# A change to a kernel

A Trainium2 kernel in raw Bass. Each change is traced through the code before it is run; then its result is given, and at the end why.

## The inputs

From the reference program:

~~~python
D_MODEL = 1024
BATCH = 1
SEQ = 512
DEPTH = 2
N_MIXERS = 2
N_POOL_LAYERS = (DEPTH + N_MIXERS - 1) // N_MIXERS
N_MLA_LAYERS = DEPTH // N_MIXERS
EXPAND = 2
POOL_WIDTH = EXPAND * D_MODEL
POOL_WINDOWS = (2, 4, 8, 16)
N_POOL_GROUPS = len(POOL_WINDOWS)
POOL_GROUP = POOL_WIDTH // N_POOL_GROUPS
N_HEADS = 16
QK_NOPE_DIM = 128
QK_ROPE_DIM = 64
QK_HEAD_DIM = QK_NOPE_DIM + QK_ROPE_DIM
V_HEAD_DIM = 128
Q_LORA_RANK = 384
KV_LORA_RANK = 256
MLA_WIDTH = N_HEADS * V_HEAD_DIM
MLA_IN_WIDTH = Q_LORA_RANK + KV_LORA_RANK + QK_ROPE_DIM + MLA_WIDTH
ROPE_THETA = 10000.0
Q_BLOCK = 128
EPS = 1e-6
DEPTH_2 = 1
CHUNK = 64
SGU_CHUNK = 128
HEAD_DIM = 64
D_ATTN = D_MODEL // 2
N_ATTN_HEADS = D_ATTN // HEAD_DIM
D_SGU = D_MODEL // 2
SGU_GROUP_DIM = 64
N_SGU_GROUPS = D_SGU // SGU_GROUP_DIM
D_MIX = D_ATTN + D_SGU
D_IN = 3 * D_ATTN + N_ATTN_HEADS + 2 * D_SGU
D_FF = -(-8 * D_MODEL // (3 * 256)) * 256
_drawn_inputs = setup_inputs
def setup_inputs(seed=0):
    out = dict(first_inputs(seed))
    for name, value in second_inputs(seed + 1).items():
        if name != "x":
            out[name + "_2"] = value
    return out
def setup_inputs(seed=0):
    import zlib
    import numpy as np
    out = dict(_drawn_inputs(seed))
    spreads = {}
    factors = {'pool_norm': 3.101,
     'pool_scale': 4.881,
     'mla_norm': 8.0,
     'mla_q_norm': 8.0,
     'mla_kv_norm': 8.0,
     'sgu_ln_g_2': 5.489,
     'sgu_ln_b_2': 32.084}
    for name, (base, spread) in spreads.items():
        noise = np.random.default_rng([zlib.crc32(name.encode()), seed]).standard_normal(out[name].shape)
        drawn = base * np.exp(spread * noise) if base else spread * noise
        out[name] = __import__('jax').numpy.asarray(drawn.astype(out[name].dtype))
    for name, factor in factors.items():
        out[name] = (out[name] * factor).astype(out[name].dtype)
    return out
~~~

## The kernel

This version passes the check below. Parts that the changes do not touch are left out, as marked.

~~~python
from contextlib import ExitStack
import numpy as np
import concourse.bass as bass
from concourse import mybir
P = 128
S = 512
NB = S // P
D = 1024
DC = D // P
POOL_W = 2048
WINDOWS = (2, 4, 8, 16)
PAD = max(WINDOWS)
PC = POOL_W // P
PG = PC // len(WINDOWS)
POOL_ORDER = [PG * (len(WINDOWS) - 1 - n % len(WINDOWS)) + n // len(WINDOWS) for n in range(PC)]
HEADS, NOPE, ROPE, VD = 16, 128, 64, 128
HALF = ROPE // 2
QC, KC = 384 // P, 256 // P
LC = QC + KC
MLA_SCALE = float(NOPE + ROPE) ** -0.5
GH = P // HALF
GROUPS = HEADS // GH
FOX_HEADS, FOX_D = 8, 64
# ... lines 24 to 33 left out
ZN = PC - 3
# ... lines 35 to 46 left out
COLUMNS = {name: sum(n for _, n in COLUMN_SIZES[:i]) for i, (name, _) in enumerate(COLUMN_SIZES)}
N_COLUMNS = sum(n for _, n in COLUMN_SIZES)
TILE_SIZES = (("pool_u", PC), ("pool_z", PC), ("pool_group", PC * PG // 8), ("pool_out", PC), ("mla_in", LC + 1 + ZN + 1),
              ("heads", 5 * GROUPS - 1), ("mla_late", PC - ZN), ("mla_out", PC), ("mix_qk", 9), ("mix_v", 4), ("mix_z", 8),
              ("mix_out", DC), ("ffn_up", 2 * FC), ("ffn_down", FC))
TILE = {name: sum(n for _, n in TILE_SIZES[:i]) for i, (name, _) in enumerate(TILE_SIZES)}
N_TILES = sum(n for _, n in TILE_SIZES)
RING = 4
RAW = 2
HALF_D = D // 2
AHEAD = RING - 1
GROUP_TILES = ((("k", 0), ("rope", 0), ("rope", 1)), (("k", 1), ("q", 0), ("q", 1)), (("k", 2), ("q", 2)),
               (("k", 3), ("q", 3)), tuple(("v", b) for b in range(NB)))
UNITS = [(kind, g, j) for g in range(GROUPS) for tile in GROUP_TILES for kind, j in tile]
UNIT = {u: i for i, u in enumerate(UNITS)}
# ... lines 62 to 67 stand in the diff
        if (kind, j) in tile:
            before = tile[:tile.index((kind, j))]
            return i, 0 if kind == "v" else sum(CHUNKS_OF[k] for k, _ in before)
EARLY = LC + 1 + ZN - 3
def group_tile(g, i):
    return TILE["mla_in"] + EARLY if (g, i) == (0, 0) else TILE["heads"] - 1 + len(GROUP_TILES) * g + i
def sweep(engine, n, tail=0, first=0):
    turn_1, turns = max(1, -(-first // RING)), (n - tail) // RING
    done = min(turn_1 * RING, n)
    for unit in range(first, done):
        yield 0, unit
    if turns > turn_1 + 1:
        with engine.Fori(turn_1, turns) as turn:
            for j in range(RING):
                yield turn, j
        done = turns * RING
    for unit in range(done, n):
        yield 0, unit
def starts(turn, j, n):
    return isinstance(turn, int) and j < n
class NormSemaphores:
    def __init__(self, sem, stage, before, chunks, common):
        self.before, self.chunks = before, chunks
        self.mean, self.prepared, self.inv, self.xg_hi, self.xg_lo = common
        self.x_ready = sem(f"{stage}_x_ready") if stage != "pool" else None
        self.squared = sem(f"{stage}_squared")
        self.summed = sem(f"{stage}_summed")
class HeadSemaphores:
    def __init__(self, sem, kind):
        self.scores = sem(f"{kind}_scores")
        self.peaks = sem(f"{kind}_peaks")
# ... lines 99 to 104 left out
def build(nc, x_in, stream, columns, counts_in, positions, rows_in, w_s, spill, xg_spill, out):
# ... lines 106 to 110 left out
    with ctx:
        def sem(name):
            return ctx.enter_context(nc.semaphore(name))
# ... lines 114 to 120 left out
        def plain(ap):
            return ap.bitcast(f32)
# ... lines 123 to 156 left out
        y_hi = place(48, "y_hi", [P, PC, S], f32r)
        y_lo = place(16, "y_lo", [P, PC, S], f32r)
# ... lines 159 to 161 left out
        cos, sin = place(154.5, "cos", [P, S]), place(156.5, "sin", [P, S])
# ... lines 163 to 175 left out
        turned_1, turned_2 = place(72, "turned_1", [P, S]), place(74, "turned_2", [P, S])
        rope_t, rope_2 = place(143, "rope_t", [P, S]), place(108, "rope_2", [P, S])
        turned_hi, turned_lo = (place(145 + 4 * i, f"turned_hl_{i}", [P, 2, S], f32r) for i in range(2))
# ... lines 179 to 207 left out
        bank = [ctx.enter_context(nc.psum_tensor(f"bank{b}", [P, S], f32)) for b in range(8)]
# ... lines 209 to 218 left out
        norm = {n: NormSemaphores(sem, n, before, DC * i, common)
                for i, (n, before) in enumerate((("pool", 0), ("mla", 1), ("mix", 2), ("ffn", 4)))}
# ... lines 221 to 227 left out
        y_hi_done, y_lo_done = sem("y_hi_done"), sem("y_lo_done")
        chunk_done = sem("chunk_done")
        pos_in, angle_ready, table_done = sem("pos_in"), sem("angle_ready"), sem("table_done")
        mla_evac, lat_squared, lat_summed = sem("mla_evac"), sem("lat_squared"), sem("lat_summed")
        lat_mean, lat_prepared, lat_inv = sem("lat_mean"), sem("lat_prepared"), sem("lat_inv")
        lat_ready, lat_hi_done, lat_lo_done = sem("lat_ready"), sem("lat_hi_done"), sem("lat_lo_done")
        rope_k_summed = sem("rope_k_summed")
        rope_k_ready, rope_k_hi_done, rope_k_lo_done = sem("rope_k_ready"), sem("rope_k_hi_done"), sem("rope_k_lo_done")
        mz_silu = sem("mz_silu")
        x_spilled, x_back = sem("x_spilled"), sem("x_back")
# ... lines 238 to 244 stand in the diff
        inv_t_sum, inv_t_ready = sem("inv_t_sum"), sem("inv_t_ready")
        v_summed, fv_hi_done, fv_lo_done = sem("v_summed"), sem("fv_hi_done"), sem("fv_lo_done")
        f_summed, gate_abs_ready, gate_log, log_f_ready = sem("f_summed"), sem("gate_abs_ready"), sem("gate_log"), sem("log_f_ready")
        c_summed, c_hi_done, c_ready = sem("c_summed"), sem("c_hi_done"), sem("c_ready")
        head_stacked = [sem(f"head_stacked_{i}") for i in range(2)]
# ... lines 250 to 264 left out
        def unit_tile(u):
            return group_tile(u[1], unit_place(u[0], u[2])[0])
        def ends_tile(u):
            return GROUP_TILES[unit_place(u[0], u[2])[0]][-1] == (u[0], u[2])
        def wait_unit(engine, u):
            if ends_tile(u):
                engine.wait_ge(tile_used, unit_tile(u) + 1)
            else:
                engine.wait_ge(unit_done, sum(not ends_tile(o) for o in UNITS[:UNIT[u] + 1]))
        def by_scalar(u):
            return u[0] == "rope" and u[1] > 0 and u[2] == 1
        def evacuated(u):
            return sum(not by_scalar(o) for o in UNITS[:UNIT[u] + 1])
        def hi_units(u):
            return sum(o[0] != "rope" for o in UNITS[:UNIT[u] + 1])
# ... lines 280 to 286 left out
        def _(sp):
# ... lines 288 to 291 left out
            def load(turn, j):
                if not starts(turn, j, RAW):
                    sp.wait_ge(tile_lo, turn * RING + (j - RAW + 1))
                    sp.dma_start(raw[:, j % RAW, :], stream[turn * RING + j]).then_inc(tile_loaded[j % RAW], 16)
            def rope_rows(g, part, halves):
                if part == 0:
                    sp.wait_ge(turned_hi_done, 2 * g + 2)
                else:
                    sp.wait_ge(turned_lo_done, 2 * g + 2)
                for i in halves:
                    source, at = (turned_hi, turned_lo)[part], HALF * (2 * part + i)
                    for h in range(GH):
                        sp.dma_start(plain(rope_q[at:at + HALF, g % 2, h, :]),
                                     plain(source[HALF * h:HALF * h + HALF, i, :])).then_inc(rope_q_in, 16)
            def reload(i):
                first, n = ZX_AT.index((i, 0)), ZX_PARTS[i][1]
# ... lines 308 to 320 stand in the diff
            for i in range(3):
                reload(i)
            load(0, TILE["heads"] + 5 * GROUPS + 1)
            sp.wait_ge(tile_used, group_tile(GROUPS - 1, GH) + 1)
            reload(3)
            def stack_head(h):
                pair, rows, slot = h // 2, slice(FOX_D * (h % 2), FOX_D * (h % 2 + 1)), plain(stacked[:, h % 2])
# ... lines 328 to 333 left out
                for at, which, source in ((0, 0, fq_hi), (FOX_D, 0, fq_lo), (0, 1, fq_hi), (0, 2, fk_hi), (FOX_D, 2, fk_hi),
                                          (0, 3, fk_lo)):
                    sp.dma_start(slot[at:at + FOX_D, which, :], plain(source[rows, pair, :])).then_inc(head_stacked[h % 2], 16)
                for at, which, part in ((FOX_D, 1, 0), (FOX_D + 2, 3, 2)):
                    sp.dma_start(slot[at:at + 2, which, :], plain(c_parts[h:h + 1, part:part + 2, :])).then_inc(head_stacked[h % 2], 16)
            for turn, j in sweep(sp, TILE["mix_z"] + 3, first=TILE["heads"] + 5 * GROUPS + 2):
                load(turn, j)
            for h in range(FOX_HEADS):
                load(0, TILE["mix_z"] + 3 + h)
                stack_head(h)
            load(0, TILE["mix_z"] + 3 + FOX_HEADS)
            sp.wait_ge(fox.scores, 3 * FOX_HEADS)
            sp.dma_start(x[:], spill).then_inc(x_back, 16)
            for turn, j in sweep(sp, N_TILES, first=TILE["mix_z"] + 4 + FOX_HEADS):
                load(turn, j)
# ... lines 349 to 352 left out
        def _(pool):
# ... lines 354 to 360 left out
                               pattern=[[-1, P]], channel_multiplier=1).then_inc(patterns, 1)
            pool.affine_select(out=upper[:], in_=upper[:], compare_op=ALU.is_ge, fill=0.0, base=0,
                               pattern=[[1, P]], channel_multiplier=-1).then_inc(patterns, 1)
            def low_tiles(n, first=0):
                for turn, j in sweep(pool, n, first=first):
# ... lines 366 to 374 stand in the diff
                for k in chunks:
                    pool.wait_ge(y_hi_done, PC + k + 1)
                    pool.tensor_tensor(y_lo[:, k, :], z[:, k, :], plain(y_hi[:, k, :]), ALU.subtract).then_inc(y_lo_done, 1)
            for step, blocks in enumerate(((0, 1), (2, 3), (0, 1), (2, 3))):
                n = TILE["mix_z"] + 8 + min(step, 2)
                if n > first:
                    low_tiles(n, first=first)
                    first = n
                for b in blocks:
                    if step < 2:
# ... lines 385 to 389 left out
                        pool.tensor_tensor(zv[:, b, :], zv[:, b, :], ln_b[:], ALU.add).then_inc(zvn_ready, 1)
                    else:
                        pool.wait_ge(zvn_hi_done, b + 1)
                        pool.tensor_tensor(zvn_lo[:, b, :], zv[:, b, :], plain(zvn_hi[:, b, :]), ALU.subtract).then_inc(zvn_lo_done, 1)
            low_tiles(N_TILES, first=first)
        @block.scalar
        def _(act):
            own = [0]
            def settle(instruction):
                own[0] += 1
                instruction.then_inc(asteps, 1)
                act.wait_ge(asteps, own[0])
            def split_tile(stage, turn, j):
# ... lines 403 to 409 left out
            def norm_in_chunk(n, k, xg, sq, sqsum, gain):
                act.wait_ge(n.x_ready, k + 1)
# ... lines 412 to 415 left out
            def norm_root(n):
                act.wait_ge(n.prepared, n.before + 1)
# ... lines 418 to 441 left out
            for n in range(PC):
                split_tile("pool_z", 0, n)
                if n in (6, 9):
                    i = (n - 6) // 3
                    act.wait_ge(angle_ready, i + 1)
                    act.activation((sin, cos)[i][:], reduced[:], ACT.Sin).then_inc(table_done, 1)
# ... lines 448 to 456 left out
            def y_high(k, before=0):
                act.wait_ge(mla.out if before else y_ready, k + 1)
                act.activation(y_hi[:, k, :], z[:, k, :], ACT.Copy).then_inc(y_hi_done, 1)
            def out_stage(stage, norm_chunk, first=0):
                for k in range(first, PC):
                    split_tile(stage, 0, k)
# ... lines 463 to 472 left out
            out_stage("pool_out", lambda k: norm_in_chunk(norm["mla"], k, mla_xg_hi, mla_sq, mla_sqsum, lambda c: col("mla_norm", c)))
            def unit_high(u):
# ... lines 475 to 480 left out
                act.activation(target[:, j, :], bank[UNIT_BANK[UNIT[u]]][:], ACT.Copy).then_inc(unit_hi, 1)
            def prepare_tile(g, i):
                for n, (kind, k) in enumerate(GROUP_TILES[i]):
                    if kind != "rope":
                        unit_high((kind, g, k))
                    elif by_scalar((kind, g, k)):
                        wait_unit(act, (kind, g, k))
# ... lines 488 to 494 stand in the diff
            def prepare(g, j):
                for i in (j,) if j < GH - 1 else (j, GH):
                    prepare_tile(g, i)
            def turn_split(g):
                act.wait_ge(turned, 2 * g + 2)
                if g:
                    act.wait_ge(rope_q_in, 256 * g)
                for i, t in enumerate((turned_1, turned_2)):
                    act.activation(turned_hi[:, i, :], t[:], ACT.Copy).then_inc(turned_hi_done, 1)
            act.dma_start(spill, x[:]).then_inc(x_spilled, 16)
            for u in range(LC + 1 + ZN):
# ... lines 506 to 508 left out
                if u == 0:
                    norm_root(norm["mla"])
                if u == 1:
                    act.wait_ge(norm["mla"].xg_lo, norm["mla"].chunks + DC)
                    for i, part in enumerate((mla_xg_hi, mla_xg_lo)):
                        act.dma_start(xg_spill[:, :, i, :], plain(part[:])).then_inc(zx_spilled, 16)
                if 1 <= u <= LC:
                    act.wait_ge(mla_evac, u)
                    act.activation(lat_sq[:, u - 1, :], lat[:, u - 1, :], ACT.Square).then_inc(lat_squared, 1)
                if u == LC + 1:
# ... lines 519 to 527 left out
                if u > LC + 1:
                    n = u - LC - 2
                    act.wait_ge(mla_evac, LC + 1 + n + 1)
# ... lines 531 to 533 left out
            act.wait_ge(mla_evac, LC + 1 + ZN)
            act.activation(z[:, ZN - 1, :], z[:, ZN - 1, :], ACT.Silu).then_inc(mz_silu, 1)
            def exps(s, h, target):
                for b in range(NB):
                    act.wait_ge(s.peaks, 3 * h + SCORE_BANK[b] + 1)
# ... lines 539 to 544 left out
            def normalise_last(h, target, before=0):
                b = NB - 1
                act.wait_ge(sum_inverted, before + h + 1)
# ... lines 548 to 558 left out
            exps(mla, 0, prob)
            normalise_last(0, prob)
            prepare_tile(0, GH)
            for h in range(HEADS):
                g, j = h // GH + 1, h % GH
                transposed_high(mla, h, prob_t_hi)
                if h + 1 < HEADS:
# ... lines 566 to 573 stand in the diff
                else:
                    split_tile("mla_out", 0, 0)
                if h > 12:
                    n = h - 13 + ZN
                    act.wait_ge(mla_evac, LC + 1 + n + 1)
# ... lines 579 to 585 stand in the diff
            for k in range(14, PC):
                y_high(k, PC)
            n = norm["mix"]
            def mix_norm_chunk(k):
                act.wait_ge(n.x_ready, k + 1)
# ... lines 591 to 596 left out
            out_stage("mla_out", mix_norm_chunk, first=1)
# ... lines 598 to 601 left out
            for u in range(9):
                split_tile("mix_qk", 0, u)
                if u == 0:
                    act.wait_ge(n.prepared, n.before + 1)
                    act.activation(inv_1[:], mean_sq[:], ACT.Sqrt).then_inc(n.inv, 1)
                    act.wait_ge(n.prepared, n.before + 2)
                    act.activation(inv[:], mean_sq[:], ACT.Sqrt).then_inc(n.inv, 1)
                elif u != 5:
# ... lines 610 to 738 left out
        def _(dve):
            own = [0]
            def settle(instruction):
                own[0] += 1
                instruction.then_inc(steps, 1)
                dve.wait_ge(steps, own[0])
            def low_chunk(n, k, xg_hi, xg_lo, gain):
                dve.wait_ge(n.xg_hi, n.chunks + k + 1)
                dve.scalar_tensor_tensor(xg_lo[:, k, :], x[:, k, :], gain(k), plain(xg_hi[:, k, :]),
                                         ALU.mult, ALU.subtract).then_inc(n.xg_lo, 1)
            def sum_chunk(n, k, pairs):
                if k:
# ... lines 751 to 753 left out
                    for total, square in pairs:
                        dve.tensor_tensor(total, total, square(k), ALU.add).then_inc(n.summed, 1)
            def norm_chunk(n, k, xg_hi, xg_lo, gain, pairs):
                low_chunk(n, k, xg_hi, xg_lo, gain)
                sum_chunk(n, k, pairs)
            def norm_mean(n, b, source_scale=1.0 / D):
                dve.wait_ge(n.mean, n.before + 1)
                settle(dve.tensor_scalar(mean_sq[:], b[:], source_scale, EPS, ALU.mult, ALU.add))
# ... lines 762 to 768 stand in the diff
                    if k < DC:
                        take_bank(stage, n, k)
                    if k:
                        norm_chunk(n, k - 1, xg_hi, xg_lo, gain, [(sqsum[:], lambda c: sq[:, c % 2, :])])
            def rope_angles(i):
                if i == 0:
                    dve.wait_ge(pos_in, 16)
                    settle(dve.tensor_copy(angle[:], pos_i[:]))
                    settle(dve.tensor_scalar(angle[:], angle[:], col("inv_freq"), None, ALU.mult))
                settle(dve.tensor_scalar(turns_of[:], angle[:], 1.0 / TWO_PI, (0.0, 0.25)[i], ALU.mult, ALU.add))
                settle(dve.tensor_scalar(turns_of[:], turns_of[:], ROUNDER, None, ALU.add))
                settle(dve.tensor_scalar(turns_of[:], turns_of[:], ROUNDER, None, ALU.subtract))
                if i:
                    dve.wait_ge(table_done, 1)
                settle(dve.scalar_tensor_tensor(reduced[:], turns_of[:], -TWO_PI_PARTS[0], angle[:], ALU.mult, ALU.add))
                for part in TWO_PI_PARTS[1:]:
                    settle(dve.scalar_tensor_tensor(reduced[:], turns_of[:], -part, reduced[:], ALU.mult, ALU.add))
                if i:
                    settle(dve.tensor_scalar(reduced[:], reduced[:], TWO_PI / 4, None, ALU.add))
# ... lines 788 to 790 left out
            for i in range(2):
                dve.tensor_tensor(fold[:, ROPE * i:ROPE * (i + 1)], ident[:, 0:ROPE], ident[:, ROPE:P], ALU.add).then_inc(made, 1)
# ... lines 793 to 804 left out
            dve.wait_ge(n.inv, n.before + 1)
            def pooled_low(c):
                dve.wait_ge(pooled_hi_done, PC)
                dve.tensor_tensor(pooled_lo[:, c, :], pooled[:, c, :], plain(pooled_hi[:, c, :]),
                                  ALU.subtract).then_inc(pooled_lo_done, 1)
            for c in range(PC):
# ... lines 811 to 826 left out
                dve.tensor_tensor(dst[:, 0:edge], other[:, 0:edge], u[:, PAD:PAD + edge], ALU.subtract).then_inc(pooled_ready, 1)
# ... lines 828 to 833 left out
            def y_low(c):
                dve.wait_ge(y_hi_done, c + 1)
                dve.tensor_tensor(y_lo[:, c, :], z[:, c, :], plain(y_hi[:, c, :]), ALU.subtract).then_inc(y_lo_done, 1)
# ... lines 837 to 847 left out
            residual("pool_out", "mla", mla_xg_hi, mla_xg_lo, mla_sq, mla_sqsum, lambda k: col("mla_norm", k))
            norm_mean(norm["mla"], bank[MEAN_BANK])
            dve.wait_ge(norm["mla"].inv, norm["mla"].before + 1)
            def unit_low(u):
                kind, g, j = u
                hi, lo = {"k": (k_hi, k_lo), "q": (q_hi, q_lo), "v": (v_hi, v_lo)}[kind]
                dve.wait_ge(unit_hi, hi_units(u))
# ... lines 855 to 866 stand in the diff
                        dve.wait_ge(turned_hi_done, 2 * g)
                    settle(dve.tensor_tensor(turned_1[:], source, cos[:], ALU.mult))
                    dve.tensor_tensor(turned_2[:], source, sin[:], ALU.mult).then_inc(unit_evac, 1)
                else:
# ... lines 871 to 882 stand in the diff
                    dve.wait_ge(turned_hi_done, 2 * g + i + 1)
                    dve.tensor_tensor(turned_lo[:, i, :], t[:], plain(turned_hi[:, i, :]), ALU.subtract).then_inc(turned_lo_done, 1)
            def prepare_tile(g, i):
                for kind, k in GROUP_TILES[i]:
                    if kind == "rope":
                        turn_half(g, k)
                    else:
                        unit_low((kind, g, k))
            for u in range(LC + 1 + ZN):
# ... lines 892 to 894 left out
                source = bank[u % 4][:]
                if u < LC:
                    dve.tensor_tensor(lat[:, u, :], source, inv[:], ALU.mult).then_inc(mla_evac, 1)
                elif u == LC:
                    dve.wait_ge(table_done, 2)
                    dve.tensor_tensor(rope_a[0:ROPE, :], bank[u % 4][0:ROPE, :], cos[0:ROPE, :], ALU.mult)
                    dve.scalar_tensor_tensor(rope_a[ROPE:P, :], bank[u % 4][ROPE:P, :], col("rope_sign")[ROPE:P, :],
                                             sin[ROPE:P, :], ALU.mult, ALU.mult).then_inc(mla_evac, 1)
                    dve.wait_ge(mla_evac, LC + 1)
                    dve.tensor_tensor(rope_a[:], rope_a[:], inv[:], ALU.mult).then_inc(rope_k_ready, 1)
                    for i, (first, last) in enumerate(((0, QC), (QC, LC))):
                        dve.wait_ge(lat_squared, last)
                        for c in range(first + 1, last):
                            t = dve.tensor_tensor(lat_sqsum[:, i, :], lat_sq[:, c, :],
                                                  lat_sq[:, first, :] if c == first + 1 else lat_sqsum[:, i, :], ALU.add)
# ... lines 910 to 913 left out
                else:
                    dve.tensor_tensor(z[:, u - LC - 1, :], source, inv[:], ALU.mult).then_inc(mla_evac, 1)
# ... lines 916 to 920 left out
                if u == LC + 2:
# ... lines 922 to 926 left out
                    dve.tensor_tensor(rope_k_lo[:], bank[5][:], plain(rope_k_hi[:]), ALU.subtract).then_inc(rope_k_lo_done, 1)
                if u == LC + 4:
                    for c in range(LC):
                        dve.wait_ge(lat_hi_done, c + 1)
                        dve.tensor_tensor(lat_lo[:, c, :], lat[:, c, :], plain(lat_hi[:, c, :]), ALU.subtract).then_inc(lat_lo_done, 1)
                if u == EARLY:
                    turned_low(0)
            def peaks(s, h, scale, banks):
                for i in banks:
                    blocks = ((0, 1), (2,), (3,))[i]
                    dve.wait_ge(s.scores, 3 * h + i + 1)
                    if h >= 2:
                        dve.wait_ge(s.exped, NB * (h - 1))
                    for b in blocks:
                        target = bank[i][:, SCORE_AT[b]:SCORE_AT[b] + P * (b + 1)]
                        t = dve.tensor_tensor_reduce(out=target, in0=target, in1=mask[:, S - P * (b + 1):], scale=-scale, scalar=LARGEST,
                                                     op0=ALU.add, op1=ALU.min, accum_out=neg_peak[:, h % 2, b:b + 1])
                    t.then_inc(s.peaks, 1)
            def normalise(s, h, prob, before=0):
                dve.wait_ge(s.exped, NB * (h + 1))
                dve.reciprocal(inv_sum[:, h % 2, :], row_sum[:, h % 2, :]).then_inc(sum_inverted, 1)
                dve.wait_ge(sum_inverted, before + h + 1)
# ... lines 949 to 951 left out
            def transposed_low(s, h, hi, lo, blocks):
                for b in blocks:
                    dve.wait_ge(s.prob_t_hi, NB * h + b + 1)
                    dve.tensor_tensor(lo[:, COLUMN[b]:COLUMN[b + 1]], bank[3 + b % 2][:, 0:S - P * b],
                                      plain(hi[:, COLUMN[b]:COLUMN[b + 1]]), ALU.subtract).then_inc(s.prob_t_lo, 1)
            def prepare(g, j):
                if j == 0:
                    unit_low(("k", g, 0))
                    turn_half(g, 0)
# ... lines 961 to 964 left out
                prepare_tile(0, j)
            peaks(mla, 0, MLA_SCALE, (0, 1, 2))
            normalise(mla, 0, prob)
            prepare_tile(0, GH)
            for h in range(HEADS):
# ... lines 970 to 993 stand in the diff
            for k in range(DC + 1):
                if k < DC:
                    take_bank("mla_out", n, k)
                if k:
                    norm_chunk(n, k - 1, mix_xg_hi, mix_xg_lo, lambda c: gain12[:, c:c + 1], pairs)
            dve.wait_ge(n.mean, n.before + 1)
            settle(dve.tensor_scalar(mean_sq[:], bank[6][:], 1.0 / D, EPS, ALU.mult, ALU.add))
            dve.reciprocal(mean_sq[:], mean_sq[:]).then_inc(n.prepared, 1)
            dve.wait_ge(n.inv, n.before + 1)
            dve.wait_ge(n.mean, n.before + 2)
            settle(dve.tensor_tensor(mean_sq[:], bank[7][:], inv_1[:], ALU.mult))
            settle(dve.tensor_tensor(mean_sq[:], mean_sq[:], inv_1[:], ALU.mult))
            settle(dve.tensor_scalar(mean_sq[:], mean_sq[:], 1.0 / D, EPS, ALU.mult, ALU.add))
            dve.reciprocal(mean_sq[:], mean_sq[:]).then_inc(n.prepared, 1)
            dve.wait_ge(n.inv, n.before + 2)
            dve.tensor_tensor(inv[:], inv[:], inv_1[:], ALU.mult).then_inc(inv_both, 1)
            dve.wait_ge(inv_both, 1)
            def qk_low(u):
                hi, lo = (fq_hi, fq_lo) if u < 4 else (fk_hi, fk_lo)
                dve.wait_ge(qk_hi, u + 1)
                dve.tensor_tensor(lo[:, u % 4, :], qk_t[:, u % 2, :], plain(hi[:, u % 4, :]), ALU.subtract).then_inc(qk_lo, 1)
            for u in range(9):
# ... lines 1016 to 1043 left out
                if u == 7:
                    dve.wait_ge(gate_log, 1)
                    dve.tensor_tensor(log_f[:], gate[:], gate_abs[:], ALU.subtract).then_inc(log_f_ready, 1)
# ... lines 1047 to 1050 left out
            dve.tensor_scalar(c_parts[:, 2:4, :], plain(c_parts[:, 0:2, :]), -1.0, None, ALU.mult).then_inc(c_ready, 1)
# ... lines 1052 to 1056 left out
            dve.tensor_tensor(ws_lo[:], ws_raw[:], plain(ws_hi[:]), ALU.subtract).then_inc(ws_lo_done, 1)
            dve.wait_ge(inv_t_ready, 1)
            for b in range(NB):
                dve.wait_ge(fv_hi_done, b + 1)
                dve.scalar_tensor_tensor(fv_lo[:, b, :], bank[b][:], inv_t[:, b:b + 1], plain(fv_hi[:, b, :]),
                                         ALU.mult, ALU.subtract).then_inc(fv_lo_done, 1)
            def attn_low(pair):
                dve.wait_ge(attn_hi_done, pair + 1)
                dve.scalar_tensor_tensor(attn_lo[:, pair, :], attn[:, pair, :], col("out_norm", pair), plain(attn_hi[:, pair, :]),
                                         ALU.mult, ALU.subtract).then_inc(attn_lo_done, 1)
            def gate_groups(groups):
                dve.wait_ge(z_gelu, 2)
                for g in groups:
# ... lines 1070 to 1072 left out
                    dve.scalar_tensor_tensor(mine, bank[6 + g // 2 % 2][:, at:at + NB * SGU_D].rearrange("p (b d) -> p b d", b=NB),
                                             col("b_s", g), mine, ALU.add, ALU.mult).then_inc(sgu_gated, 1)
            peaks(fox, 0, 1.0, (0, 1, 2))
            normalise(fox, 0, f_prob, HEADS)
            for h in range(FOX_HEADS):
# ... lines 1078 to 1097 left out
                if h == 4:
                    dve.wait_ge(ln_rstd, 1)
                    for b in range(NB):
                        dve.tensor_scalar(zv[:, b, :], zv[:, b, :], moments[:, b, 0:1], rstd[:, b:b + 1],
                                          ALU.subtract, ALU.mult).then_inc(ln_centred, 1)
# ... lines 1103 to 1121 left out
            for c in range(SC):
                dve.wait_ge(sgu_hi_done, c + 1)
                dve.scalar_tensor_tensor(sgu_lo[:, c, :], bank[6 + c % 2][:], col("out_norm", AC + c), plain(sgu_hi[:, c, :]),
                                         ALU.mult, ALU.subtract).then_inc(sgu_lo_done, 1)
# ... lines 1126 to 1128 left out
            for k in range(DC + 1):
                if k < DC:
# ... lines 1131 to 1134 left out
                    dve.tensor_tensor(x[:, k, :], t, x[:, k, :], ALU.add).then_inc(n.x_ready, 1)
# ... lines 1136 to 1139 left out
            dve.wait_ge(norm["ffn"].inv, norm["ffn"].before + 1)
            def act_low(turn, n):
                index = turn * 2 + n
                dve.wait_ge(act_hi_done, index + 1)
                dve.tensor_tensor(act_lo[:, index, :], up[:, n % 2, :], plain(act_hi[:, index, :]), ALU.subtract).then_inc(act_lo_done, 1)
# ... lines 1145 to 1167 left out
            for b in range(NB):
# ... lines 1169 to 1171 left out
                dve.tensor_scalar(fin_inv[:, b:b + 1], fin_sq[:, b, 0:1], fin_sq[:, b, 1:2], D * EPS, ALU.add,
                                  ALU.add).then_inc(fin_summed, 1)
# ... lines 1174 to 1177 left out
        def _(pe):
            def three(target, a_hi, a_lo, b_hi, b_lo, start, stop):
                pe.matmul(target, a_hi, b_hi, start=start, stop=False)
                pe.matmul(target, a_hi, b_lo, start=False, stop=False)
                return pe.matmul(target, a_lo, b_hi, start=False, stop=stop)
            def wblock(t, i, width=P):
                return w_hi[:, t % RING, width * i:width * (i + 1)], w_lo[:, t % RING, width * i:width * (i + 1)]
            def wait_tile(turn, t):
                pe.wait_ge(tile_lo, turn * RING + (t + 1))
            def projection(stage, turn, j, b, xg_hi, xg_lo, first=None):
                t = TILE[stage] + j
                wait_tile(turn, t)
                for k in range(DC):
                    if first is not None:
                        pe.wait_ge(first.xg_lo, first.chunks + k + 1)
                    last = three(b[:], *wblock(t, k), xg_hi[:, k, :], xg_lo[:, k, :], k == 0, k == DC - 1)
                last.then_inc(tile_used, 1)
# ... lines 1195 to 1210 stand in the diff
                    pe.wait_ge(in_evac, turn * RING + (j - 3))
                projection("pool_u", turn, j, bank[j % 4], pool_xg_hi, pool_xg_lo, n if starts(turn, j, 1) else None)
                if starts(turn, j, 2) and j == 1:
                    pe.wait_ge(made, 1)
                    mean(n.summed, DC - 1, pool_sqsum[:], bank[MEAN_BANK], n.mean)
            for turn, j in sweep(pe, PC):
                pe.wait_ge(in_evac, turn * RING + (PC + j - 3))
                projection("pool_z", turn, j, bank[j % 4], pool_xg_hi, pool_xg_lo)
            for i in range(PC * PG // 8):
# ... lines 1220 to 1223 left out
                for half in range(2):
# ... lines 1225 to 1229 left out
                    for k in range(PG):
                        last = three(bank[c % 4][:], *wblock(t, PG * half + k), pooled_hi[:, PG * group + k, :],
                                     pooled_lo[:, PG * group + k, :], k == 0, k == PG - 1)
                    last.then_inc(tile_used if half else half_tile, 1)
            out_product("pool_out", 0)
            def unit(u):
                kind, g, j = u
                i = UNIT[u]
                before = [n for n in range(i) if UNIT_BANK[n] == UNIT_BANK[i]]
                if before and by_scalar(UNITS[before[-1]]):
                    pe.wait_ge(rope_copied, UNITS[before[-1]][1])
                elif before:
                    pe.wait_ge(unit_evac, evacuated(UNITS[before[-1]]))
                elif i == 4:
                    pe.wait_ge(mla_evac, LC + 1 + ZN)
# ... lines 1245 to 1252 left out
                else:
                    first, chunks, base = QC if kind == "k" else 0, CHUNKS_OF[kind], unit_place(kind, j)[1]
# ... lines 1255 to 1263 left out
            for u in range(LC + 1 + ZN):
                if u < 4:
                    pe.wait_ge(n.x_ready, u + 5)
                else:
                    pe.wait_ge(mla_evac, u - 3)
                if u == EARLY:
                    pe.wait_ge(lat_lo_done, LC)
# ... lines 1271 to 1280 left out
            def scores_mla(h, blocks):
                g, j = divmod(h, GH)
                pe.wait_ge(unit_evac, evacuated(("q", g, j if h else GH - 1)))
                if j == 0:
                    pe.wait_ge(rope_q_in, 256 * (g + 1))
                for b in blocks:
                    i, at, n = SCORE_BANK[b], SCORE_AT[b], P * (b + 1)
                    if h and b != 1:
                        pe.wait_ge(mla.exped, NB * (h - 1) + (2, 3, 4)[i])
                    target = bank[i][:, at:at + n]
                    a = slice(P * b, P * (b + 1))
                    three(target, q_hi[:, j, a], q_lo[:, j, a], k_hi[:, j, 0:n], k_lo[:, j, 0:n], True, False)
                    pe.matmul(target, rope_q[:, g % 2, j, a], rope_k_hi[:, 0:n], start=False, stop=False)
                    last = pe.matmul(target, rope_q[:, g % 2, j, a], rope_k_lo[:, 0:n], start=False, stop=True)
                    if b:
                        last.then_inc(mla.scores, 1)
# ... lines 1297 to 1305 left out
            def weigh_mla(h):
                if h:
                    pe.wait_ge(mla.out, h)
                j = h % GH
                pe.wait_ge(unit_evac, evacuated(("v", h // GH, NB - 1)))
                for b in range(NB):
                    pe.wait_ge(mla.prob_t_lo, NB * h + b + 1)
                    a = slice(VD * j, VD * (j + 1))
                    r = slice(COLUMN[b], COLUMN[b + 1])
                    last = three(bank[5][:, P * b:S], v_hi[:, b, a], v_lo[:, b, a], prob_t_hi[:, r], prob_t_lo[:, r],
                                 b == 0, b == NB - 1)
                last.then_inc(mla.weighted, 1)
# ... lines 1318 to 1320 left out
            def late_gate(n):
# ... lines 1322 to 1324 left out
                if n < 2:
                    pe.wait_ge(unit_evac, evacuated(UNITS[-2 + n]))
                else:
                    pe.wait_ge(mla_evac, LC + 1 + ZN + 1)
                for k in range(DC):
                    i, c = ZX_AT[k]
                    last = three(bank[6 + n % 2][:], *wblock(t, k), zx[i][:, c, 0, :], zx[i][:, c, 1, :], k == 0, k == DC - 1)
                last.then_inc(tile_used, 1)
            for j in range(1, GH):
                prepare_tile(0, j)
            scores_mla(0, range(NB))
# ... lines 1336 to 1351 stand in the diff
                    pe.wait_ge(f_ready, 1)
                elif u >= 4:
                    pe.wait_ge(qk_ready, u - 3)
                else:
                    pe.wait_ge(n.x_ready, u + 5)
# ... lines 1357 to 1414 left out
            def scores_fox(h, banks):
                slot, tail = stacked[:, h % 2], FOX_D + 4
                pe.wait_ge(head_stacked[h % 2], 8 * 16 * (h // 2 + 1))
                for i in banks:
                    blocks = ((0, 1), (2,), (3,))[i]
# ... lines 1420 to 1457 left out
            for first in (0, 4):
                for n in range(first, first + 4):
                    t = TILE["mix_out"] + n
                    wait_tile(0, t)
                    if first:
                        pe.wait_ge(norm["ffn"].x_ready, n - 3)
# ... lines 1464 to 1487 left out
            for turn, j in sweep(pe, 2 * FC):
                if starts(turn, j, 4):
                    pe.wait_ge(n.x_ready, j + 5)
# ... lines 1491 to 1517 left out
def kernel(x, positions, pool_norm, pool_w_in, pool_w_group, pool_scale, pool_w_out, mla_norm, mla_w_in,
# ... lines 1519 to 1545 left out
    for name, w in (("pool_out", pool_w_out), ("mla_out", mla_w_out)):
        chunks = w.shape[0] // P
# ... lines 1548 to 1619 left out
~~~

## The check

Each version is built for the chip and then run in the instruction-level simulator with its race detector on. The run must end, and the outputs must be finite and agree with the reference within bounds. A version can fail by a data race, a semaphore race, a deadlock, NaN or inf, wrong values, a read of memory that it has not written, or a refusal by the build. The simulator fills memory that was never written with NaN and refuses most reads of bytes that still belong to an earlier tile.

## Change 1, to the kernel above

~~~diff
--- before.py
+++ after.py
@@ -62,6 +62,7 @@
 UNIT_BANK = [(4 + i) % 8 for i in range(10)] + [6, 7, 5, 6] + [6 + i % 2 for i in range(14, len(UNITS))]
 CHUNKS_OF = {"k": KC, "q": QC, "rope": QC}
 ZX_PARTS = ((108, 3), (143, 3), (72, 1), (64, 1))
+OUT_BANK = {"pool_out": 4, "mla_out": 7}
 ZX_AT = [(i, c) for i, (_, n) in enumerate(ZX_PARTS) for c in range(n)]
 def unit_place(kind, j):
     for i, tile in enumerate(GROUP_TILES):
@@ -238,7 +239,7 @@
         zx_spilled, zx_back = sem("zx_spilled"), sem("zx_back")
         unit_done, unit_hi, unit_evac = sem("unit_done"), sem("unit_hi"), sem("unit_evac")
         turned, turned_hi_done, turned_lo_done, rope_q_in = sem("turned"), sem("turned_hi_done"), sem("turned_lo_done"), sem("rope_q_in")
-        rope_copied = sem("rope_copied")
+        rope_copied, turn_steps, y_last_done = sem("rope_copied"), sem("turn_steps"), sem("y_last_done")
         mla, fox = HeadSemaphores(sem, "mla_head"), HeadSemaphores(sem, "fox_head")
         probs, sum_inverted = sem("head_probs"), sem("sum_inverted")
         qk_ready, qk_hi, qk_lo = sem("qk_ready"), sem("qk_hi"), sem("qk_lo")
@@ -308,13 +309,12 @@
                 sp.dma_start(plain(zx[i][:]), xg_spill[:, first:first + n, :, :]).then_inc(zx_back, 16)
             for turn, j in sweep(sp, TILE["heads"]):
                 load(turn, j)
-            for i in range(5 * GROUPS):
+            for i in range(5 * GROUPS + 1):
                 load(0, TILE["heads"] + i)
                 if i < 4:
                     rope_rows(0, i // 2, (i % 2,))
-                elif i >= 8 and (i - 3) % 5 < 2:
-                    rope_rows((i - 3) // 5, (i - 3) % 5, (0, 1))
-            load(0, TILE["heads"] + 5 * GROUPS)
+                elif i >= 9 and (i - 4) % 5 < 2:
+                    rope_rows((i - 4) // 5, (i - 4) % 5, (0, 1))
             sp.wait_ge(mla.scores, 3 * 12)
             sp.wait_ge(zx_spilled, 32)
             sp.wait_ge(rope_q_in, 256 * GROUPS)
@@ -366,9 +366,25 @@
                     pool.wait_ge(tile_hi, turn * RING + (j + 1))
                     pool.tensor_tensor(w_lo[:, j % RING, :], raw[:, j % RAW, :], plain(w_hi[:, j % RING, :]),
                                        ALU.subtract).then_inc(tile_lo, 1)
-            low_tiles(TILE["mla_out"] + 1)
+            def turn_rows(g):
+                pool.wait_ge(unit_evac, evacuated(("rope", g, 0)))
+                pool.wait_ge(rope_copied, g)
+                for i, (t, table, op) in enumerate(((turned_1, sin, ALU.subtract), (turned_2, cos, ALU.add))):
+                    pool.tensor_tensor(rope_t[:], rope_2[:], table[:], ALU.mult).then_inc(turn_steps, 1)
+                    pool.wait_ge(turn_steps, 2 * g - 1 + i)
+                    pool.tensor_tensor(t[:], t[:], rope_t[:], op).then_inc(turned, 1)
+                    pool.wait_ge(turned, 2 * g + i + 1)
+                for i, t in enumerate((turned_1, turned_2)):
+                    pool.wait_ge(turned_hi_done, 2 * g + i + 1)
+                    pool.tensor_tensor(turned_lo[:, i, :], t[:], plain(turned_hi[:, i, :]), ALU.subtract).then_inc(turned_lo_done, 1)
+            first = 0
+            for g in range(1, GROUPS):
+                low_tiles(group_tile(g, 0) + AHEAD + 1, first=first)
+                first = group_tile(g, 0) + AHEAD + 1
+                turn_rows(g)
+            low_tiles(TILE["mla_out"] + 1, first=first)
             first = TILE["mla_out"] + 1
-            for n, chunks in enumerate((range(0, 4), range(4, 8), range(8, 10), range(10, PC))):
+            for n, chunks in enumerate((range(0, 4), range(4, 6), range(6, 8), ())):
                 if n:
                     low_tiles(first + 1, first=first)
                     first += 1
@@ -488,7 +504,9 @@
                         if g > 1:
                             act.wait_ge(turned, 2 * g)
                         act.activation(rope_2[:], bank[UNIT_BANK[UNIT[(kind, g, k)]]][:], ACT.Copy).then_inc(rope_copied, 1)
-                    if n == 0:
+                    if g and i == 1 and n == 0:
+                        turn_split(g)
+                    if n == (1 if g and i == 1 else 0):
                         t = group_tile(g, i)
                         stage = "mla_in" if t < TILE["heads"] else "heads"
                         split_tile(stage, 0, t - TILE[stage])
@@ -566,8 +584,6 @@
                     exps(mla, h + 1, prob)
                     normalise_last(h + 1, prob)
                 if g < GROUPS:
-                    if j == 2:
-                        turn_split(g)
                     prepare(g, j)
                 elif h < HEADS - 1:
                     split_tile("mla_late", 0, h - 12)
@@ -579,7 +595,7 @@
                     act.activation(z[:, n, :], z[:, n, :], ACT.Silu).then_inc(mz_silu, 1)
                     if h + 2 < HEADS:
                         settle(act.activation(inv_sum[:, h % 2, 0:1], ones[:, 0:1], ACT.Exp))
-                for k in {12: range(0, 4), 13: range(4, 8), 15: range(8, 14)}.get(h, ()):
+                for k in {12: range(0, 4), 13: range(4, 6), 14: range(6, 8), 15: range(8, 14)}.get(h, ()):
                     y_high(k, PC)
             act.wait_ge(mla.weighted, HEADS)
             act.dma_start(x[:], spill).then_inc(x_back, 16)
@@ -762,7 +778,7 @@
                 dve.reciprocal(mean_sq[:], mean_sq[:]).then_inc(n.prepared, 1)
             def take_bank(stage, n, k):
                 dve.wait_ge(tile_used, TILE[stage] + 2 * (k + 1))
-                dve.tensor_tensor(x[:, k, :], bank[(k + 4) % 8][:], x[:, k, :], ALU.add).then_inc(n.x_ready, 1)
+                dve.tensor_tensor(x[:, k, :], bank[(k + OUT_BANK[stage]) % 8][:], x[:, k, :], ALU.add).then_inc(n.x_ready, 1)
             def residual(stage, name, xg_hi, xg_lo, sq, sqsum, gain):
                 n = norm[name]
                 for k in range(DC + 1):
@@ -855,12 +871,8 @@
                 dve.tensor_tensor(lo[:, j, :], bank[UNIT_BANK[UNIT[u]]][:], plain(hi[:, j, :]), ALU.subtract).then_inc(unit_evac, 1)
             def turn_half(g, j):
                 u = ("rope", g, j)
-                if by_scalar(u):
-                    source = rope_2[:]
-                    dve.wait_ge(rope_copied, g)
-                else:
-                    source = bank[UNIT_BANK[UNIT[u]]][:]
-                    wait_unit(dve, u)
+                source = bank[UNIT_BANK[UNIT[u]]][:]
+                wait_unit(dve, u)
                 if j == 0:
                     if g:
                         dve.wait_ge(turned_lo_done, 2 * g)
@@ -871,12 +883,8 @@
                     settle(dve.tensor_tensor(rope_t[:], source, sin[:], ALU.mult))
                     dve.tensor_tensor(turned_1[:], turned_1[:], rope_t[:], ALU.subtract).then_inc(turned, 1)
                     dve.wait_ge(turned, 2 * g + 1)
-                    last = dve.tensor_tensor(rope_t[:], source, cos[:], ALU.mult)
-                    if by_scalar(u):
-                        settle(last)
-                    else:
-                        last.then_inc(unit_evac, 1)
-                        dve.wait_ge(unit_evac, evacuated(u))
+                    dve.tensor_tensor(rope_t[:], source, cos[:], ALU.mult).then_inc(unit_evac, 1)
+                    dve.wait_ge(unit_evac, evacuated(u))
                     dve.tensor_tensor(turned_2[:], turned_2[:], rope_t[:], ALU.add).then_inc(turned, 1)
             def turned_low(g):
                 for i, t in enumerate((turned_1, turned_2)):
@@ -970,24 +978,23 @@
                 g, j = h // GH + 1, h % GH
                 transposed_low(mla, h, prob_t_hi, prob_t_lo, (0, 1))
                 if h + 1 < HEADS:
-                    peaks(mla, h + 1, MLA_SCALE, (0,))
+                    peaks(mla, h + 1, MLA_SCALE, (0, 1))
                 transposed_low(mla, h, prob_t_hi, prob_t_lo, (2, 3))
                 if h + 1 < HEADS:
-                    peaks(mla, h + 1, MLA_SCALE, (1, 2))
+                    peaks(mla, h + 1, MLA_SCALE, (2,))
                     normalise(mla, h + 1, prob)
-                if g < GROUPS and j == 2:
-                    turn_half(g, 1)
                 dve.wait_ge(mla.weighted, h + 1)
                 dve.wait_ge(mz_silu, h + 1)
                 dve.tensor_tensor(z[:, h, :], bank[5][:], z[:, h, :], ALU.mult).then_inc(mla.out, 1)
                 if g < GROUPS:
                     prepare(g, j)
-                    if j == 2:
-                        turned_low(g)
                 elif h < HEADS - 1:
                     n = h - 12
                     dve.wait_ge(tile_used, TILE["mla_late"] + n + 1)
                     dve.tensor_tensor(z[:, ZN + n, :], bank[6 + n % 2][:], inv[:], ALU.mult).then_inc(mla_evac, 1)
+            for k in range(8, PC):
+                dve.wait_ge(y_hi_done, PC + k + 1)
+                dve.tensor_tensor(y_lo[:, k, :], z[:, k, :], plain(y_hi[:, k, :]), ALU.subtract).then_inc(y_last_done, 1)
             n = norm["mix"]
             dve.wait_ge(x_back, 16)
             pairs = [(mix_sqsum[:, i, :], lambda c, i=i: mix_sq[:, c % 2, i, :]) for i in range(2)]
@@ -1195,16 +1202,21 @@
             def mean(sem_in, value, total, b, sem_out):
                 pe.wait_ge(sem_in, value)
                 pe.matmul(b[:], ones[:], total, start=True, stop=True).then_inc(sem_out, 1)
-            def out_product(stage, before):
-                for turn, j in sweep(pe, PC, tail=PC):
-                    t = TILE[stage] + j
-                    wait_tile(turn, t)
-                    for i in range(8):
-                        k = 8 * (j % 2) + i
-                        if j < 2:
-                            pe.wait_ge(y_lo_done, before + k + 1)
-                        last = three(bank[(j // 2 + 4) % 8][:], *wblock(t, i), y_hi[:, k, :], y_lo[:, k, :], k == 0, k == PC - 1)
+            def out_tile(stage, j, before, part):
+                t = TILE[stage] + j
+                wait_tile(0, t)
+                for i in part:
+                    k = 8 * (j % 2) + i
+                    if j < 2 and before and k >= 8:
+                        pe.wait_ge(y_last_done, k - 7)
+                    elif j < 2:
+                        pe.wait_ge(y_lo_done, before + k + 1)
+                    last = three(bank[(j // 2 + OUT_BANK[stage]) % 8][:], *wblock(t, i), y_hi[:, k, :], y_lo[:, k, :], k == 0, k == PC - 1)
+                if part[-1] == 7:
                     last.then_inc(tile_used, 1)
+            def out_product(stage, before, first=0):
+                for j in range(first, PC):
+                    out_tile(stage, j, before, range(8))
             n = norm["pool"]
             for turn, j in sweep(pe, PC):
                 if not starts(turn, j, 4):
@@ -1336,16 +1348,19 @@
             prepare_tile(0, GH)
             for h in range(HEADS):
                 g, j = h // GH + 1, h % GH
-                for blocks in ((0, 1), (2, 3)):
+                for blocks, behind in (((0, 1), (0, 1, 2)), ((2, 3), (3,))):
                     transposes(mla, h, prob, probs, NB * (h + 1), blocks)
                     if h + 1 < HEADS:
-                        scores_mla(h + 1, blocks)
+                        scores_mla(h + 1, behind)
+                    else:
+                        pe.wait_ge(mla_evac, LC + 1 + ZN + 2)
+                        out_tile("mla_out", 0, PC, range(4) if blocks[0] == 0 else range(4, 8))
                 weigh_mla(h)
                 if g < GROUPS:
                     prepare(g, j)
                 elif h < HEADS - 1:
                     late_gate(h - 12)
-            out_product("mla_out", PC)
+            out_product("mla_out", PC, 1)
             n = norm["mix"]
             for u in range(9):
                 if u == 8:
~~~

### Trace

1. The hunks, in order.
 - `OUT_BANK`: pool_out base bank 4, mla_out base bank 7.
 - New semaphores `turn_steps` and `y_last_done`.
 - SP: loop to `5 * GROUPS + 1`, `rope_rows` for g>0 moved to i = 5g+4 and 5g+5.
 - Pool: `turn_rows(g)` on turned_1/2, rope_t, rope_2, turned_lo; y_lo chunks cut to 0..7.
 - ACT: `turn_split(g)` moves into `prepare_tile(g, 1)`; one tile split there moves from n=0 to n=1; y_high 6,7 move to h=14.
 - DVE: `take_bank` uses OUT_BANK; `turn_half(g,1)` and `turned_low(g)` go for g>0; peaks split (0,1)/(2); y_lo 8..15 written after the head loop with `y_last_done`.
 - PE: `out_tile`, score blocks (0,1,2)/(3), output tile 0 interleaved at h=15.

2. Numbers. TILE: mla_in 56, heads 76, mla_late 95, mla_out 98, mix_qk 114. LC=5, ZN=13, EARLY=16. group_tile(g,0)=75+5g for g≥1: 80, 85, 90. The split helper's body is left out.

3. Is `turn_rows` ordered with its producers? DVE settles `turned_1 = source*cos`, then writes turned_2 with `.then_inc(unit_evac, 1)`. Pool waits for `evacuated(("rope", g, 0))` and `rope_copied` ≥ g, so both products and rope_2 are present. g=1: rope_t write makes turn_steps 1, wait 2g-1+0=1; turned becomes 3, wait 3; second rope_t makes 2, wait 2; turned 4, wait 4. g=3: steps 5 and 6, turned 7 and 8. Each reuse of rope_t follows a wait on its reader. The arithmetic (x1 cos - x2 sin, x1 sin + x2 cos) matches the g=0 branch.

4. Are the overwrites safe? ACT copies into rope_2 for g>1 after `turned` ≥ 2g, which is Pool's last read for g-1. DVE overwrites turned_1 after turned_lo_done and turned_hi_done ≥ 2g, covering both readers. turned_hi is rewritten after rope_q_in ≥ 256g, and Pool's turned_lo write follows turned_hi_done, which comes behind that same wait. At g=1 DVE's own turned_low(0) gave turned_lo_done 2, and DVE waited for it before the unit_evac increment that releases Pool, so two engines' increments do not mix. All Pool operands are SBUF; PSUM, which the Trainium skill's GPSIMD Engine Reference denies it, is untouched.

5. Can SP, Pool and ACT block each other? Pool lowers tiles 0..83, then turn_rows(1). `load` of tile t waits tile_lo ≥ t-1. At i=9 SP loads 85 (needs 84 lowered tiles, present), then waits turned_hi_done 4. ACT in prepare_tile(1,1) runs unit_high(k1), then turn_split(1), needing turned 4 and rope_q_in 256, neither behind tile 84. Its delayed split follows at n=1, and Pool lowers more after turn_rows. i=10 loads 86 once 85 tiles are lowered, then rope_rows(1,1). For g=2 the bounds are tiles 0..88, i=14 loads 90; for g=3, tiles 0..93, i=19 loads 95, i=20 loads 96. Tile (g,1) is group_tile(g,0)+1, already lowered. The trailing load of 96 is absorbed by the longer loop, so no load is lost or doubled.

6. Do the `sweep` pieces cover each tile once? (84,0): 0..3, Fori(1,21) to 83. (89,84): turn_1=21, turns=22, done=84, then 84..88. (94,89): done=92, 89..91 then 92,93. (99,94): done=96, 94,95 then 96..98. No gap.

7. Is rope_q late or overwritten early? scores_mla(4) in h=3 needs rope_q_in 512; rope_rows(1) runs around h=1. rope_rows(2) writes slot 0 around h=5, behind unit ("rope",2,0), which PE issues after all group-0 scores. The zx reloads over 108, 143 and 72 wait for rope_q_in 1024, which follows Pool's last turned_lo write. This closes the alias with rope_2, rope_t, turned_1/2 and the cosine table.

8. Does the new score order deadlock? For h+1, blocks 0,1,2 write banks 0 and 1 after exped 4h+2 and 4h+3, counts of head h, already met because transposes(h) waits for probs 4(h+1). DVE peaks (0,1) needs scores 3(h+1)+2, given by block 2, issued before transposes (2,3). Those transposes reuse banks 3/4 after transposed_low (0,1), which DVE runs earlier. Bank 2 follows with block 3. ACT begins exps(h+1) after transposed_high(h), so prob is not overwritten under the transposes. At once different engines touch different banks; the increments per head remain three.

9. Is bank 7 free at h=15? late_gate uses banks 6,7,6. mla_evac is 19 before them, 20 after n=0, 21 after n=1. The wait `LC + 1 + ZN + 2` is 21: bank 7 evacuated. Scores use 0..2, transposes 3,4, weighting 5, so the open group in bank 7 is not disturbed. The skill's PSUM page confines first_mm's clearing to the accessed bank.

10. Does the early product get its inputs? It waits tile_lo ≥ 99 (Pool's piece ends at 98) and y_lo_done 17..24. y_high: 0..3 at h=12, 4,5 at h=13, 6,7 at h=14. Pool: chunks 0..3, tile 99, chunks 4,5, tile 100, chunks 6,7, tile 101. The matching ACT splits come at h=13 to h=15, each before or independent of what PE blocks. None needs tile 98 finished: the h=15 split, three ahead as the pattern of calls implies, reuses the slot of 97, used at h=14. tile_used rises only for part ending in 7, once.

11. Chunks 8..15: DVE, after mla.out 16, waits y_hi_done PC+k+1 and increments y_last_done; PE j=1 waits k-7 = 1..8. ACT's y_high 8..15 needs mla.out ≤ 16, already given, so no cycle. These writes come later than before, after every head's weighting. ACT's y_hi 8..13 over zx[3] and zx[2] remains behind mla_evac 22.

12. Other output banks: j//2 = 1..7 gives 0..6. Banks 0..4 are free because weigh_mla(15) waited on prob_t_lo, itself after probs. Banks 5 and 6 are free because y_last_done follows mla.out 16 and mla_evac 22. take_bank reads (k+7)%8, the same banks, at tile_used 100, 102, ... . The mix projections on banks 0..3 wait x_ready u+5, while only u+2 is needed; means in banks 6,7 follow all sums. pool_out keeps its banks and 16 iterations, `sweep` with tail=PC having yielded 0..15 too.

13. Forecast. No count, alias or order fails. Unprinted lines could matter through another waiter on y_lo_done, which now ends at 24; none is printed. The riskiest new access is Pool's in-place update of turned_1/turned_2 across engines, closed by `pool.wait_ge(unit_evac, evacuated(("rope", g, 0)))` together with DVE's waits on turned_lo_done and turned_hi_done. The version is expected to pass.

Verdict before the run: it passes the check (chance of passing: 84 in 100).

### Result

The version passed the check. It also gave the right result on a Trainium2 chip.

## Why change 1 passed

A near version read memory that it had not written, or went out of bounds:

~~~text
RuntimeError: Attempt to read data for sbuf tensor zx_3 (id: 115) accessed memory that's potentially conflicting with
  - y_hi (line 121, 
~~~

From that version to this one:

~~~diff
--- before.py
+++ after.py
@@ -385,5 +385,5 @@
             low_tiles(TILE["mla_out"] + 1, first=first)
             first = TILE["mla_out"] + 1
-            for n, chunks in enumerate((range(0, 4), range(4, 6), range(6, 10), ())):
+            for n, chunks in enumerate((range(0, 4), range(4, 6), range(6, 8), ())):
                 if n:
                     low_tiles(first + 1, first=first)
@@ -596,5 +596,5 @@
                     if h + 2 < HEADS:
                         settle(act.activation(inv_sum[:, h % 2, 0:1], ones[:, 0:1], ACT.Exp))
-                for k in {12: range(0, 4), 13: range(4, 6), 14: range(6, 10), 15: range(10, 14)}.get(h, ()):
+                for k in {12: range(0, 4), 13: range(4, 6), 14: range(6, 8), 15: range(8, 14)}.get(h, ()):
                     y_high(k, PC)
             act.wait_ge(mla.weighted, HEADS)
@@ -993,5 +993,5 @@
                     dve.wait_ge(tile_used, TILE["mla_late"] + n + 1)
                     dve.tensor_tensor(z[:, ZN + n, :], bank[6 + n % 2][:], inv[:], ALU.mult).then_inc(mla_evac, 1)
-            for k in range(10, PC):
+            for k in range(8, PC):
                 dve.wait_ge(y_hi_done, PC + k + 1)
                 dve.tensor_tensor(y_lo[:, k, :], z[:, k, :], plain(y_hi[:, k, :]), ALU.subtract).then_inc(y_last_done, 1)
@@ -1208,6 +1208,6 @@
                 for i in part:
                     k = 8 * (j % 2) + i
-                    if j < 2 and before and k >= 10:
-                        pe.wait_ge(y_last_done, k - 9)
+                    if j < 2 and before and k >= 8:
+                        pe.wait_ge(y_last_done, k - 7)
                     elif j < 2:
                         pe.wait_ge(y_lo_done, before + k + 1)
~~~

`y_hi` starts at 48 KiB with 2 KiB per chunk, so chunks 8 and 9 occupy 64 to 68. `ZX_PARTS` puts one chunk of hi and lo halves, 4 KiB, at 64: exactly `zx_3`. `late_gate` reads it for k = 7, since `ZX_AT[7]` is (3, 0), and the last such read is `late_gate(2)` at h = 14, after `weigh_mla(14)`.

The passing version writes chunks 8 to 13 at h = 15. There `act.wait_ge(mla_evac, LC + 1 + n + 1)` has n = 15 and waits for 22, which DVE reaches only after evacuating `late_gate(2)`. The overwrite therefore follows the last read.

The near version used `14: range(6, 10)`. At h = 14 the same wait has n = 14 and asks only for 21, the evacuation of `late_gate(1)`. ACT could then write `y_hi` 8 and 9 before PE read `zx_3`. The message names a read of `zx_3` against `y_hi`; it is cut before the instructions, so the pair is likely `late_gate(2)` against `y_high(8)` or `y_high(9)`.

The deciding rule comes from the code's addresses and semaphore counts; the message confirms the alias. The near version's effect on a chip is not run.

The trace in hindsight. The forecast was right. Step 11 decided it: it puts `y_hi` 8..13 over `zx[3]` and `zx[2]` "behind mla_evac 22", and 5 + 1 + 15 + 1 is 22. It gave no byte sum and did not test h = 14, where the wait is only 21. Step 13 ranked the in-place turn on Pool as riskiest; the near run shows the `zx_3` overlay was a tight place too.

Step 10 rests on the left-out body of `split_tile`, as its words "as the pattern of calls implies" admit, and step 8 relies on unprinted increments of `probs`. The pass supports both and shows no failure from an unprinted waiter on `y_lo_done`.

To carry over. When a change moves a write to an earlier loop trip, add up which overlaid buffer each chunk covers, and check that the wait on that trip counts the last read of that buffer, not the one before it.
